# A change to a kernel

A Trainium2 kernel in raw Bass. Each change is traced through the code before it is run; then its result is given, and at the end why.

## The inputs

From the reference program:

~~~python
D_MODEL = 1024
BATCH = 1
SEQ = 256
DEPTH = 2
N_MEM = 256
D_MIX = D_MODEL
D_CONV = D_MIX // 4
D_ATTN = D_MIX // 2
D_SSM = D_MIX // 4
ATTN_HEAD_DIM = 64
ATTN_HEADS = D_ATTN // ATTN_HEAD_DIM
SB_BLOCK = 128
CONV_WIDTH = 31
SSM_GROUP = 16
SSM_GROUPS = D_SSM // SSM_GROUP
SSM_STATE = 64
MEM_HEADS = 4
MEM_HEAD_DIM = D_MODEL // MEM_HEADS
PEER_HEADS = 8
PEER_KEYS = 128
PEER_EXPERTS = PEER_KEYS * PEER_KEYS
PEER_QDIM = 256
PEER_HALF = PEER_QDIM // 2
PEER_TOPK = 16
PEER_CHUNK = 128
D_IN = 2 * D_CONV + 3 * D_ATTN + D_SSM
EPS = 1e-6
kernel_name = 'hybrid_conv_sba_s5_peer_block'
_drawn_inputs = setup_inputs
def setup_inputs(seed: int = 0) -> dict:
    key = jax.random.key(seed)
    ks = iter(jax.random.split(key, 48))
    f32 = jnp.float32
    def nrm(shape, scale):
        return jax.random.normal(next(ks), shape, f32) * scale
    def gain(shape):
        return 1.0 + nrm(shape, 0.02)
    L = DEPTH
    G, P, H = SSM_GROUPS, SSM_STATE, SSM_GROUP
    return {
        'x': nrm((BATCH, SEQ, D_MODEL), 1.0),
        'mem': nrm((BATCH, N_MEM, D_MODEL), 1.0),
        'norm_mix_g': gain((L, D_MODEL)),
        'w_in': nrm((L, D_MODEL, D_IN), D_MODEL ** -0.5),
        'conv_w': nrm((L, CONV_WIDTH, D_CONV), CONV_WIDTH ** -0.5),
        'conv_b': nrm((L, D_CONV), 0.02),
        'conv_ln_g': gain((L, D_CONV)),
        'conv_ln_b': nrm((L, D_CONV), 0.02),
        'ssm_lambda_re': -0.5 + nrm((L, G, P), 0.01),
        'ssm_lambda_im': math.pi * jnp.arange(P, dtype=f32) + nrm((L, G, P), 0.01),
        'ssm_log_dt': jax.random.uniform(next(ks), (L, G), f32, math.log(1e-3), math.log(1e-1)),
        'ssm_b_re': nrm((L, G, P, H), (2.0 * H) ** -0.5),
        'ssm_b_im': nrm((L, G, P, H), (2.0 * H) ** -0.5),
        'ssm_c_re': nrm((L, G, H, P), (2.0 * P) ** -0.5),
        'ssm_c_im': nrm((L, G, H, P), (2.0 * P) ** -0.5),
        'ssm_d': nrm((L, D_SSM), 1.0),
        'ssm_glu_w': nrm((L, D_SSM, D_SSM), D_SSM ** -0.5),
        'ssm_glu_b': nrm((L, D_SSM), 0.02),
        'grp_norm_g': gain((L, D_MIX)),
        'w_out': nrm((L, D_MIX, D_MODEL), D_MIX ** -0.5),
        'norm_mem_g': gain((L, D_MODEL)),
        'mem_norm_g': gain((L, D_MODEL)),
        'w_mq': nrm((L, D_MODEL, D_MODEL), D_MODEL ** -0.5),
        'w_mkv': nrm((L, D_MODEL, 2 * D_MODEL), D_MODEL ** -0.5),
        'w_mo': nrm((L, D_MODEL, D_MODEL), D_MODEL ** -0.5),
        'norm_ffn_g': gain((L, D_MODEL)),
        'peer_wq': nrm((L, D_MODEL, PEER_HEADS * PEER_QDIM), D_MODEL ** -0.5),
        'peer_sub_keys': nrm((L, PEER_HEADS, 2, PEER_KEYS, PEER_HALF), PEER_HALF ** -0.5),
        'peer_u': nrm((L, PEER_EXPERTS, D_MODEL), D_MODEL ** -0.5),
        'peer_v': nrm((L, PEER_EXPERTS, D_MODEL), 0.5),
        'final_norm_g': gain((D_MODEL,)),
    }
def setup_inputs(seed=0):
    import zlib
    import numpy as np
    out = dict(_drawn_inputs(seed))
    spreads = {}
    factors = {'ssm_lambda_re': 7.879,
     'ssm_glu_b': 3.126,
     'norm_mem_g': 3.785,
     'mem_norm_g': 3.515,
     'final_norm_g': 2.763}
    for name, (base, spread) in spreads.items():
        noise = np.random.default_rng([zlib.crc32(name.encode()), seed]).standard_normal(out[name].shape)
        drawn = base * np.exp(spread * noise) if base else spread * noise
        out[name] = __import__('jax').numpy.asarray(drawn.astype(out[name].dtype))
    for name, factor in factors.items():
        out[name] = (out[name] * factor).astype(out[name].dtype)
    return out
~~~

## The kernel

This version passes the check below. Parts that the changes do not touch are left out, as marked.

~~~python
import math
import concourse.bass as bass
from concourse import mybir
from contextlib import ExitStack
F32 = mybir.dt.float32
BF16 = mybir.dt.bfloat16
U32 = mybir.dt.uint32
I32 = mybir.dt.int32
ALU = mybir.AluOpType
ACT = mybir.ActivationFunctionType
AXX = mybir.AxisListType.X
P = 128
S = 256
NC = S // P
D = 1024
KT = D // P
L = 2
M = 256
EPS = 1e-6
CH = 256
CT = CH // P
TAPS = 31
HALO = TAPS - 1
AH, AD = 8, 64
G, GH, GP = 16, 16, 64
ST = G * GP // P
MH, MD = 4, 256
PH, NK, TOP = 8, 128, 16
EXPERTS = NK * NK
BIG = 1e30
GONE = -3e38
MAGIC = 1.5 * 2 ** 23
TURN = 6.2831845
PI2 = (6.28125, 0.0019350051879882812, 3.019916050561733e-07)
BW = 256
LIN = (["u", "val", "gate"] + ["q"] * 2 + ["k"] * 2 + ["v"] * 2 + ["mk"] * 4 + ["mv"] * 4
       + ["out"] * 4 + ["mq"] * 4 + ["mo"] * 4 + ["wq"] * 8)
NLIN = len(LIN)
NBLK = NLIN + 1
FIRST = {s: LIN.index(s) for s in LIN}
PRM, _at = {}, 0
for _n, _w in (("conv_w", CT * TAPS), ("conv_b", 2), ("ln_g", 2), ("ln_b", 2), ("ssm_d", 2), ("glu_b", 2),
               ("grp_g", KT), ("mix_g", KT), ("mem_g", KT), ("memn_g", KT), ("ffn_g", KT), ("lam_re", ST), ("lam_im", ST),
               ("log_dt", ST), ("b", 512), ("c", 512), ("glu_w", 512)):
    PRM[_n] = (_at, _at + _w)
    _at += _w
NPRM = _at
NVEC = PRM["b"][0]
RING = 3
EARLY = 32
WIDE = 10
AHEAD = 1
STAY = 2
POCKET = WIDE + STAY + 2
SLOTS = 9
DIAGS = 4
WARM = 3
TP = P + 1
PER = PH * TOP
NST = L * NC
NG = NST * PER
G0 = 100
BEGIN = [0] + [G0 + PER * i + 4 for i in range(NST - 1)]
LAST = G0 + NG + 8
NEVER = 10 ** 9
LATER = [0] + [5] * (NST - 1)
def att_tick(ci, g, step):
    return BEGIN[ci] + 31 + 4 * g + step if ci else (30, 31, 32, 32, 33, 34, 35, 36)[step] + 3 * g
KEYS_AT = [[15, 15] + [13 + i * 27 // 18 for i in range(2, 14)] + [32, 32, 34, 35, 37, 38] + [40 + i for i in range(8)]
           + [53 + i for i in range(4)],
           [113 + i * 3 // 4 for i in range(32)]]
MIX_AT = [6 + i if i < 6 else 12 + (i - 6) * 3 // 2 for i in range(18)]
MQ_AT = [59 + i * 3 // 2 for i in range(8)]
SSM_LATER = [6, 0, 0, 0]
HEADS = [[0, 1, 2, 3], [5, 0, 7, 6, 1, 4, 2, 3], [0, 1, 2, 3, 4], [7, 0, 1, 2, 6, 5, 3, 4]]
KEPT = [[3, 4], [3, 4]]
POCKETS = [[6, 5], [6, 5]]
WQ_AT = [[89, 91, 93, 95], [94 + i * 5 // 2 for i in range(8)],
         [94 + 4 * i for i in range(5)], [94, 98] + [106 + 8 * i for i in range(6)]]
def late_heads(ci):
    if ci % NC == 0:
        return []
    return [(h, TOP * h - 25) for h in range(PH) if h not in HEADS[ci - 1]]
def turned_anew(ci, h):
    return h == late_heads(ci)[0][0] or (ci, h) == (1, PH - 1)
TAKER = ["vector" if (n < 16 or 104 <= n < 144) and n % 8 in (2, 4, 7)
         or n < NG - PER and 44 <= n % PER < 60 and n % 4 == 2 else "tensor" for n in range(NG)]
TAKEN = [TAKER[:n].count(TAKER[n]) for n in range(NG)]
FINAL = [G0 + PER * (NST - 1) + 14, G0 + PER * NST + 3]
SINGLE = NG - 4
HELD = {2: 8, 3: 7}
SLOT = [n % 7 for n in range(20)] + [(6, 8, 0, 1, 7, 2, 3, 4, 5)[n % 9] for n in range(NG - 20)]
USED = [SLOT[:n].count(SLOT[n]) for n in range(NG)]
def in_slot_before(n):
    return max(k for k in range(n) if SLOT[k] == SLOT[n])
def back(ap):
    (pstep, pn), (step, n) = ap.ap
    return bass.AP(ap.tensor, ap.offset + step * (n - 1), [[pstep, pn], [-step, n]])
def begun(pieces):
    return [[next(p, NEVER), p] for p in pieces]
def go_on(strands, tick):
    for s in strands:
        while s[0] <= tick:
            s[0] = next(s[1], NEVER)
def build(nc, x_d, mem_d, blocks_d, prm_d, rows_d, experts0_d, experts1_d, out_d):
    ctx = ExitStack()
    with ctx:
        def sb(name, shape, dt=F32):
            return ctx.enter_context(nc.sbuf_tensor(name, shape, dt))
        def sem(name):
            return ctx.enter_context(nc.semaphore(name))
        x = sb("x", [P, NC, D])
        slots = sb("slots", [P, SLOTS, 2 * D])
        ring = sb("ring", [P, RING, KT * BW])
        kept = sb("kept", [P, STAY, KT * BW])
        prm = sb("prm", [P, NPRM])
        keys = sb("keys", [P, 2 * PH, NK])
        scores = sb("scores", [P, PH, 2 * NK])
        htok = sb("htok", [P, 2, D])
        T = sb("phasor", [P, ST, 2, TP])
        cneg = sb("cneg", [P, ST, 32])
        kv = sb("kv", [P, KT * BW])
        kT = kv[:, 0:4 * S].rearrange("p (t s) -> p t s", t=4)
        vt = kv[:, 4 * S:].rearrange("p (c n) -> p c n", c=NC)
        memK = sb("memK", [P, KT, M])
        memV = sb("memV", [P, 2, D])
        hT = sb("hT", [P, KT, P])
        W_ = sb("w", [P, 2 * ST * TP])
        pr_ = sb("products", [P, 2048])
        uT = sb("uT", [P, CT, P])
        va = sb("va", [P, CT, P])
        sg = sb("sg", [P, CT, P])
        pad = sb("pad", [P, CT, HALO + P])
        qT = sb("qT", [P, 4, P])
        ident = sb("ident", [P, P])
        mask = sb("mask", [P, P], BF16)
        ident16 = sb("ident16", [P, P], BF16)
        onec = sb("onec", [P, 1])
        zero = sb("zero", [P, 1])
        epsb = sb("epsb", [P, 1])
# ... lines 141 to 191 left out
        W = W_[:, 0:2 * ST * P].rearrange("p (t r s) -> p t r s", t=ST, r=2)
# ... lines 193 to 221 left out
        bank = [ctx.enter_context(nc.psum_tensor(f"bank{i}", [P, 512], F32)) for i in range(8)]
        def prm_of(name):
            a, b = PRM[name]
            return prm[:, a:b]
        def gain(name, i):
            a = PRM[name][0] + i
            return prm[:, a:a + 1]
        Bl = prm_of("b").rearrange("p (a r n) -> p a r n", a=2, r=2)
        Cl = prm_of("c").rearrange("p (t r n) -> p t r n", t=ST, r=2)
        gluw = prm_of("glu_w").rearrange("p (k n) -> p k n", k=CT)
        const_ok = sem("const_ok")
        x_in = [sem(f"x_in{c}") for c in range(NC)]
        mem_in = sem("mem_in")
        prm_in = sem("prm_in")
        mats_in = sem("mats_in")
        keys_in = sem("keys_in")
        rows_in = sem("rows_in")
        loaded = [sem(f"loaded{s}") for s in range(POCKET + 2)]
        arrived = [sem(f"arrived{s}") for s in range(SLOTS)]
        pair_used = sem("pair_used")
        filled = [sem(f"filled{b}") for b in range(8)]
        emptied = [sem(f"emptied{b}") for b in range(8)]
        act_step = sem("act_step")
        warm_ready = sem("warm_ready")
        norm_root = sem("norm_root")
        norm_rs = sem("norm_rs")
        norm_diag = sem("norm_diag")
# ... lines 249 to 260 left out
        conv_root = sem("conv_root")
        turned = sem("turned")
        h_left = sem("h_left")
        h_right = sem("h_right")
# ... lines 265 to 270 left out
        ssm_squared = sem("ssm_squared")
# ... lines 272 to 300 left out
        order, spots, free_at = [], [], {}
        second = []
        stays = {}
        def place(ci, what):
            l, c = divmod(ci, NC)
            h = what - FIRST["wq"]
            if c == 0 and h in KEPT[l]:
                return WIDE + KEPT[l].index(h)
            if c == 0 and h in POCKETS[l]:
                return POCKET + POCKETS[l].index(h)
            if ci == 1 and what < 2:
                return WIDE + STAY + what
            if ci == 1 and what in HELD:
                return place_of_slot(HELD[what])
            r = sum(p < WIDE for p, _ in spots) - sum(l == 0 and c and n in HELD for (l, n), c in zip(order, second))
            if EARLY - 2 * RING <= r < EARLY:
                r += RING if r < EARLY - RING else -RING
            return (r + AHEAD) % WIDE if r < EARLY else (r - EARLY) % RING
        def lain(j):
            p, n = spots[j]
            return spots.index((p, n - 1)) if n else None
        def slot_at(p):
            return 2 + (p - RING + 4) % (WIDE - RING)
        def place_of_slot(s):
            return next(p for p in range(RING, WIDE) if slot_at(p) == s)
        def home(p):
            if p < RING:
                return ring[:, p, :]
            if p < WIDE:
                return slots[:, slot_at(p), :]
            if p < WIDE + STAY:
                return kept[:, p - WIDE, :]
            if p < POCKET:
                return (W_, pr_)[p - WIDE - STAY][:, 0:KT * BW]
            if p == POCKET:
                return kv[:, :]
            return T[:, :, :, :].rearrange("p t r s -> p (t r s)")[:, 0:KT * BW]
        lateT = W_[:, 1024:2048].rearrange("p (t s) -> p t s", t=KT)
        def late_home(ci, h):
            return hT if (ci, h) == (1, PH - 1) else lateT
        block = ctx.enter_context(nc.Block())
        @block.tensor
        def _(eng):
            mm = nc.tensor.matmul
            contents = [0] * 8
            pairs_used = [0]
            def fill(b, name):
                if contents[b]:
                    eng.wait_ge(emptied[b], contents[b])
                turn[name] = (b, contents[b])
                contents[b] += 1
            def read_out(name):
                b, n = turn[name]
                eng.wait_ge(emptied[b], n + 1)
            def take(ci, what, whole=True):
# ... lines 356 to 359 left out
                p = place(ci, what)
                j = len(order)
                spots.append((p, sum(p == q for q, _ in spots)))
                order.append((l, what))
                second.append(c)
                if c == 0 and what >= FIRST["wq"] and (what - FIRST["wq"] in KEPT[l]
                                                       or what - FIRST["wq"] not in HEADS[ci]):
                    stays[l, what] = j
                if whole:
                    eng.wait_ge(loaded[p], 16 * (spots[j][1] + 1))
                return home(p), j
            def free_with(j, b):
                free_at[j] = (filled[b], contents[b])
            def free_alone(j, last):
                last.then_inc(pair_used, 1)
                pairs_used[0] += 1
                free_at[j] = (pair_used, pairs_used[0])
            def half(b, w, src, a, rest=None):
                for k in range(KT):
                    if k == KT // 2 and rest:
                        read_out(rest)
                        if rest == ("mix norm", 1, 0):
                            eng.wait_ge(loaded[spots[0][0]], 16)
                    last = mm(bank[b][:, a * P:(a + 1) * P], w[:, k, a * P:(a + 1) * P], src[:, k, :],
                              start=k == 0, stop=k == KT - 1)
                return last
            def norm_turn(ci, name, src):
                for i in range(2):
                    if i and (name, ci) == ("mix norm", 0):
                        eng.wait_ge(x_right, 1)
                    fill(5 + i, (name, i, ci))
                    for a in range(4):
                        last = nc.tensor.transpose(bank[5 + i][:, a * P:(a + 1) * P],
                                                   src[:, (4 * i + a) * P:(4 * i + a + 1) * P], ident[:, :])
                    last.then_inc(filled[5 + i], 1)
            def warm():
                eng.wait_ge(warm_ready, 1)
                for _ in range(WARM):
                    mm(bank[0][:, :], cands[:, 0:P], cands[:, :], start=True, stop=True)
                for _ in range(2):
                    mm(bank[0][:, 0:P], cands[:, 0:P], cands[:, 0:P], start=True, stop=True)
            def mix_lins(ci):
# ... lines 402 to 410 left out
                for n in range(9):
# ... lines 412 to 428 left out
                    else:
# ... lines 430 to 440 left out
                        else:
                            free_with(j, 3)
                            last.then_inc(filled[3], 1)
            def ssm(ci):
                l, c = divmod(ci, NC)
                at = BEGIN[ci] + SSM_LATER[ci]
                by, bg = (2, 5) if ci == 0 else (7, 2)
                for j in (0, 2):
                    yield at + 9 + 4 * j
                    if j == 0:
                        read_out(("lin", 0, ci))
                        eng.wait_ge(mats_in, 16 * (l + 1))
                    for e in range(2):
                        fill(5 + e, ("drive", j + e, ci))
# ... lines 455 to 462 left out
                for pair in ((0, 1), (2,), (3,)) if ci else ((0, 1), (2, 3)):
                    j = pair[-1]
                    yield at + 27 + 2 * j
                    if pair[0] == 0:
                        fill(by, ("ssm y", ci))
                        eng.wait_ge(cbar_ready, 3 * (l + 1))
                    eng.wait_ge(turned, 2 * (4 * ci + j + 1))
                    for a in range(2):
                        for n in range(4 if ci else 2):
# ... lines 472 to 552 left out
            def group_sums(ci):
# ... lines 554 to 556 left out
                eng.wait_ge(attn_squared, 2 * (ci + 1))
                eng.wait_ge(ssm_squared, CT * (ci + 1))
                for i in range(4):
                    mm(bank[4][:, 0:1], sq[:, 2 + i, :], onec[:, :], start=i == 0, stop=i == 3)
# ... lines 561 to 568 left out
                last.then_inc(filled[7], 1)
            def two_rows(ci, n, src, first, b, start, stop):
                w, j = take(ci, n)
                w = w.rearrange("p (k n) -> p k n", k=2)
# ... lines 573 to 584 left out
            def out_lins(ci):
# ... lines 586 to 588 left out
                for i, (b, first, start, stop, ticks) in enumerate(((2, 2, True, False, (41 + late, 43 + late)),
# ... lines 590 to 598 left out
                    if i == 2:
                        eng.wait_ge(ssm_squared, CT * (ci + 1))
                    if i == 3:
                        eng.wait_ge(conv_squared, CT * (ci + 1))
# ... lines 603 to 662 left out
            def mo_lins(ci):
                l = ci // NC
                at = BEGIN[ci] + LATER[ci]
                for i in range(4):
                    yield at + (73, 76, 79, 82)[i]
                    if i == 0:
                        for d in range(2):
                            fill(2 + d, ("mo", d, ci))
                    if i % 2 == 0:
                        read_out(("mem o", i // 2, ci))
                    for _ in two_rows(ci, FIRST["mo"] + i, moT, 2 * i, 2, i == 0, i == 3):
                        yield at + (74, 77, 80, 83)[i]
            def gain_rows(layer, name, banks=(5, 6)):
                eng.wait_ge(rows_in, 16 * (layer + 1))
                for i in range(2):
                    b = banks[i]
                    fill(b, ("gain", i, name))
                    for a in range(4):
                        k = 4 * i + a
                        last = mm(bank[b][:, a * P:(a + 1) * P], ident[0:KT, k:k + 1].to_broadcast([KT, P]),
                                  gains[:, :], start=True, stop=True)
                    last.then_inc(filled[b], 1)
            def final_gains(c):
                yield FINAL[c] - (3, 19)[c]
                gain_rows(L, ("final", c))
# ... lines 688 to 715 left out
            def half_scores(i):
                name = (("keys a", 0, 0), ("keys b", 0, 0))[i]
                fill(5 + i, name)
                mm(bank[5 + i][:, i * NK:(i + 1) * NK], pqT[:, 0, i, :], keys[:, i, :], start=True, stop=True)\
                    .then_inc(filled[5 + i], 1)
# ... lines 721 to 738 left out
                def scores_of(k):
                    g = heads[k]
                    if k == 0:
                        eng.wait_ge(keys_in, 16 * (l + 1))
                    read_out(("wq", g, ci))
                    b = 5 + k % 2 if ci else (5, 6, 5, 6, 4, 7)[k - 1]
                    fill(b, ("keys", g, ci))
                    for i in range(2):
                        last = mm(bank[b][:, i * NK:(i + 1) * NK], pqT[:, k % 2, i, :], keys[:, 2 * g + i, :],
                                  start=True, stop=True)
                    last.then_inc(filled[b], 1)
# ... lines 750 to 889 left out
            for ci in range(NST):
                strands += [mix_lins(ci), ssm(ci), conv(ci), attention(ci), out_lins(ci), group_sums(ci),
                            mem_part(ci), mem_attention(ci), mo_lins(ci), late_queries(ci), queries(ci)]
            strands = begun(strands + [mem_keys(l) for l in range(L)] + [final_gains(c) for c in range(NC)])
            for tick in range(LAST):
                go_on(strands, tick)
                n = tick - G0 - 2
                if 0 <= n < NG and TAKER[n] == "tensor":
                    add_expert(n)
        @block.sync
        def _(eng):
            def full(name):
                b, n = turn[name]
                eng.wait_ge(filled[b], n + 1)
            def read_out(name):
                b, n = turn[name]
                eng.wait_ge(emptied[b], n + 1)
            nc.sync.dma_start(x[:, 0, :], x_d[0:P, :]).then_inc(x_in[0], 16)
            stage = 0
            issue = [j for j in range(len(order)) if spots[j][0] < POCKET]
            for j in range(len(order)):
                if spots[j][0] >= POCKET:
                    l, p = order[j][0], spots[j][0]
                    first = FIRST["mq"] if p == POCKET else FIRST["out"] + 3
                    behind = max(k for k in range(j) if order[k] == (l, first))
                    issue.insert(issue.index(behind), j)
            for j in [j for j in issue if order[j][0] == 0 and second[j] and order[j][1] in HELD]:
                issue.remove(j)
                issue.insert(next(i for i, k in enumerate(issue) if second[k]), j)
            for j in [j for j in issue if order[j][0] == 0 and WIDE <= spots[j][0] < WIDE + STAY]:
                issue.remove(j)
                issue.insert(next(i for i, k in enumerate(issue) if second[k]), j)
            behind = next(j for j in issue if spots[j][0] == WIDE + STAY + 1)
            at = issue.index(behind)
            issue[at:at + RING] = issue[at + 1:at + RING] + [behind]
            for j in issue:
                l, n = order[j]
                what = LIN[n]
                if what == "u" and j:
                    stage += 1
                    if stage == 2:
                        full(("gain", 1, 1))
                        nc.sync.dma_start(gains[:, :], rows_d[1, :, :]).then_inc(rows_in, 16)
                        full(("keys", HEADS[1][-1], 1))
                        nc.sync.dma_start(keys[:, :, :].rearrange("p t n -> p (t n)"),
                                          blocks_d[NBLK + NLIN, :, :]).then_inc(keys_in, 16)
                if j == 2:
                    nc.sync.dma_start(memX[0][:, :, :], mem_d.rearrange("(m p) d -> p m d", p=P))\
                        .then_inc(mem_in, 16)
                if j == 3:
                    nc.sync.dma_start(gains[:, :], rows_d[0, :, :]).then_inc(rows_in, 16)
                    nc.sync.dma_start(prm[:, NVEC:], prm_d[0, :, NVEC:]).then_inc(mats_in, 16)
                if j == 5:
                    nc.sync.dma_start(x[:, 1, :], x_d[P:S, :]).then_inc(x_in[1], 16)
                if n == FIRST["mo"] and stage == 0:
                    nc.sync.dma_start(keys[:, :, :].rearrange("p t n -> p (t n)"), blocks_d[NLIN, :, :])\
                        .then_inc(keys_in, 16)
                if n == FIRST["mq"] + 2 and stage == 1:
                    read_out(("mem norm", 1, 1))
                    nc.sync.dma_start(prm[:, 0:NVEC], prm_d[1, :, 0:NVEC]).then_inc(prm_in, 16)
                    nc.sync.dma_start(prm[:, NVEC:], prm_d[1, :, NVEC:]).then_inc(mats_in, 16)
                if n == FIRST["wq"] + 2 and stage == 1:
                    full(("mo", 1, 1))
                    nc.sync.dma_start(memX[1][:, :, :], mem_d.rearrange("(m p) d -> p m d", p=P))\
                        .then_inc(mem_in, 16)
                p, _ = spots[j]
                if lain(j) is not None:
                    done, count = free_at[lain(j)]
                    eng.wait_ge(done, count)
                if p == WIDE + STAY:
                    full(("mem t", 1, 0))
                if p == WIDE + STAY + 1:
                    full(("mo", 1, 0))
                if p == POCKET:
                    full(("att o", 1, NC * l + 1))
                if p == POCKET + 1:
                    full(("ssm y", NC * l + 1))
                if j == 0:
                    left = KT * BW // 2
                    nc.sync.dma_start(home(p)[:, 0:left], blocks_d[n, :, 0:left]).then_inc(u_left, 16)
                    nc.sync.dma_start(prm[:, 0:NVEC], prm_d[0, :, 0:NVEC]).then_inc(prm_in, 16)
                    nc.sync.dma_start(home(p)[:, left:], blocks_d[n, :, left:]).then_inc(loaded[p], 16)
                    continue
                nc.sync.dma_start(home(p), blocks_d[l * NBLK + n, :, :]).then_inc(loaded[p], 16)
            full(("gain", 1, NST - 1))
            eng.wait_ge(dot_ready, NG - PER + 4)
            nc.sync.dma_start(gains[:, :], rows_d[L, :, :]).then_inc(rows_in, 16)
            for c in range(NC):
                for i, ready in enumerate((out_left, out_right)):
# ... lines 979 to 981 left out
                    if (c, i) == (0, 0):
                        eng.wait_ge(dot_ready, NG)
                    nc.sync.dma_start(out_d[c * P:(c + 1) * P, i * 512:(i + 1) * 512],
                                      outs[c][:, i * 512:(i + 1) * 512]).then_inc(stored, 16)
            eng.wait_ge(stored, 16 * 2 * NC)
# ... lines 987 to 1024 left out
        def _(eng):
            act = nc.scalar.activation
            own = [0]
            def step(ins):
                own[0] += 1
                ins.then_inc(act_step, 1)
                eng.wait_ge(act_step, own[0])
            def full(name):
                b, n = turn[name]
                eng.wait_ge(filled[b], n + 1)
                return bank[b]
            def done(ins, name):
                ins.then_inc(emptied[turn[name][0]], 1)
            def root_ahead():
                act(ahead[:, :], epsb[:, :], ACT.Sqrt)
            def root_of_x(ci, aside=False):
                c = ci % NC
                step(act(squares1 if aside else squares, x[:, c, :], ACT.Square, accum_out=ss[:, :]))
                act(root[:, :], ss[:, :], ACT.Sqrt, scale=1.0 / D, bias=epsb[:, :]).then_inc(norm_root, 1)
            def with_gains(ci, name, g, i):
                src = full((name, i, ci))
                for a in range(4):
                    last = act(hT[:, 4 * i + a, :], src[:, a * P:(a + 1) * P], ACT.Copy, scale=gain(g, 4 * i + a))
                done(last, (name, i, ci))
            def pair_of(name):
                return full(name)[:, 0:2 * P].rearrange("p (a s) -> p a s", a=2)
# ... lines 1051 to 1108 left out
            def attention(ci):
# ... lines 1110 to 1115 left out
                for step_ in range(5):
# ... lines 1117 to 1136 left out
                    if g >= 0 and g % 2:
# ... lines 1138 to 1144 left out
                        done(last, name)
            def ssm(ci):
                at = BEGIN[ci] + SSM_LATER[ci]
                yield at + 35
# ... lines 1149 to 1160 left out
                for i in range(CT):
                    act(sq[:, 6 + i, :], ys[:, i, :], ACT.Square, scale=1 / 16)
                    act(yT[:, 6 + i, :], ys[:, i, :], ACT.Copy, scale=gain("grp_g", 6 + i)).then_inc(ssm_squared, 1)
            def groups(ci):
                at = BEGIN[ci]
                yield at + (52 if ci else 48)
                name = ("sums", ci)
                done(act(groot[:, 0:2], full(name)[:, 0:2], ACT.Sqrt, bias=epsb[:, :]), name)
                yield at + (52 if ci else 48)
                name = ("conv sum", ci)
                done(act(groot[:, 2:3], full(name)[:, 0:1], ACT.Sqrt, bias=epsb[:, :]), name)
# ... lines 1172 to 1248 left out
                def scores_of(k):
                    g = heads[k]
                    name = ("keys", g, ci)
                    if ci > 1 or ci and g:
                        eng.wait_ge(scores_read, 2 * (PH * (ci - 1) + g))
                    done(act(scores[:, g, :], full(name)[:, 0:2 * NK], ACT.Copy), name)
# ... lines 1255 to 1327 left out
            def phasors(l):
                at = BEGIN[l]
                for n, i in enumerate((1, 0)):
                    yield at + (15 + n if l == 0 else SETUP_TICK[1](ANGLE_OP[1]) + 1)
                    eng.wait_ge(angle_ready, 2 * l + n + 1)
                    act(T[:, :, i, :], T[:, :, i, :], ACT.Sin, scale=TURN).then_inc(phasor_ready, 1)
            def gates():
                for q in range(NST * PH):
# ... lines 1336 to 1343 left out
                    else:
                        act(nbest[:, j, :], best[:, j, 0:1], ACT.Copy, scale=-1.0).then_inc(best_negated, 1)
                        eng.wait_ge(best_negated, q - len(HEADS[0]) + 1)
                        act(gexp[:, j, :], best[:, j, :], ACT.Exp, bias=nbest[:, j, :], accum_out=gsum[:, j, :])\
                            .then_inc(gexp_ready, 1)
# ... lines 1349 to 1366 left out
            def diagonal(n):
                q, k = divmod(n, TOP)
                i = TAKEN[n]
                if i >= DIAGS:
                    eng.wait_ge(slot_used, i - DIAGS + 1)
                act(diag[:, i % DIAGS, :], ident[:, :], ACT.Copy, scale=coef[:, q % 2, k:k + 1])\
                    .then_inc(diag_ready, 1)
# ... lines 1374 to 1410 left out
        def _(eng):
# ... lines 1412 to 1414 left out
            def stt(out, in0, scalar, in1, op0=ALU.mult, op1=ALU.mult):
                return v.scalar_tensor_tensor(out=out, in0=in0, scalar=scalar, in1=in1, op0=op0, op1=op1)
            def did(ins):
                own[0] += 1
                ins.then_inc(v_done, 1)
            def step(ins):
                did(ins)
                eng.wait_ge(v_done, own[0])
            def full(name):
                b, n = turn[name]
                eng.wait_ge(filled[b], n + 1)
                return bank[b]
            def read_out(name):
                b, n = turn[name]
                eng.wait_ge(emptied[b], n + 1)
            def done(ins, name):
                ins.then_inc(emptied[turn[name][0]], 1)
            def sm(i):
                return sp_[:, i, :]
            def exp_small(dst, x_, k, r):
                yield v.tensor_scalar(k, x_, 1.4426950408889634, MAGIC, ALU.mult, ALU.add)
                yield v.tensor_scalar(k, k, -MAGIC, -126.0, ALU.add, ALU.max)
                yield v.tensor_scalar(k, k, 127.0, None, ALU.min)
                yield stt(r, k, -0.693145751953125, x_, ALU.mult, ALU.add)
                yield stt(r, k, -1.428606765330187e-06, r, ALU.mult, ALU.add)
                yield v.tensor_scalar(dst, r, 1.0 / 5040, None, ALU.mult)
                for c in (1.0 / 720, 1.0 / 120, 1.0 / 24, 1.0 / 6, 0.5, 1.0):
                    yield stt(dst, dst, c, r, ALU.add, ALU.mult)
                yield v.tensor_scalar(powi[:, :], k, 127.0, 8388608.0, ALU.add, ALU.mult)
                yield stt(dst, dst, 1.0, powi[:, :].bitcast(F32), ALU.add, ALU.mult)
            lre, lim, dt, ang, turns = sm(0), sm(1), sm(2), sm(3), sm(6)
            uhi, ulo, decay = sm(7), sm(8), sm(9)
            def setup_ops(l):
# ... lines 1448 to 1472 left out
                if l:
                    full(("wq", POCKETS[0][1], 1))
                for q, i in ((0.0, 1), (0.25, 0)):
                    yield v.tensor_scalar(near, phase, q, MAGIC, ALU.add, ALU.add)
                    yield v.tensor_scalar(near, near, -MAGIC, None, ALU.add)
                    stt(T[:, :, i, :], phase, q, near, ALU.add, ALU.subtract).then_inc(angle_ready, 1)
                    eng.wait_ge(angle_ready, 2 * l + 2 - i)
                    yield None
                yield None
                eng.wait_ge(phasor_ready, 2 * (l + 1))
                eng.wait_ge(mats_in, 16 * (l + 1))
                co, si = T[:, :, 0, 1], T[:, :, 1, 1]
                fr, fi = sm(13), sm(14)
                yield v.tensor_tensor(sm(15), decay, co, ALU.mult)
                yield v.tensor_scalar(sm(15), sm(15), -1.0, None, ALU.add)
                yield v.tensor_tensor(sm(16), decay, si, ALU.mult)
                yield v.tensor_tensor(sm(17), lre, lre, ALU.mult)
                yield v.tensor_tensor(sm(18), lim, lim, ALU.mult)
                yield v.tensor_tensor(sm(17), sm(17), sm(18), ALU.add)
                yield v.reciprocal(sm(17), sm(17))
                yield v.tensor_tensor(fr, sm(15), lre, ALU.mult)
                yield v.tensor_tensor(sm(18), sm(16), lim, ALU.mult)
                yield v.tensor_tensor(fr, fr, sm(18), ALU.add)
                yield v.tensor_tensor(fr, fr, sm(17), ALU.mult)
                yield v.tensor_tensor(fi, sm(16), lre, ALU.mult)
                yield v.tensor_tensor(sm(18), sm(15), lim, ALU.mult)
                yield v.tensor_tensor(fi, fi, sm(18), ALU.subtract)
                yield v.tensor_tensor(fi, fi, sm(17), ALU.mult)
                cf, cg = cfg[l]
                yield v.tensor_tensor(cf, Cl[:, :, :, :], fr.unsqueeze(2).unsqueeze(3).to_broadcast([P, ST, 2, 32]),
                                      ALU.mult)
                yield v.tensor_tensor(cg, Cl[:, :, :, :], fi.unsqueeze(2).unsqueeze(3).to_broadcast([P, ST, 2, 32]),
                                      ALU.mult)
                v.tensor_tensor(Cl[:, :, 0, :], cf[:, :, 0, :], cg[:, :, 1, :], ALU.subtract).then_inc(cbar_ready, 1)
                v.tensor_tensor(cneg[:, :, :], cg[:, :, 1, :], cf[:, :, 0, :], ALU.subtract).then_inc(cbar_ready, 1)
                stt(Cl[:, :, 1, :], cg[:, :, 0, :], -1.0, cf[:, :, 1, :], ALU.mult, ALU.subtract)\
                    .then_inc(cbar_ready, 1)
            def setup(l):
                at = BEGIN[l]
                n = 0
                yield at + SETUP_TICK[l](0)
                if l == 0:
                    eng.wait_ge(const_ok, CONSTS)
                eng.wait_ge(prm_in, 16 * (l + 1))
                for ins in setup_ops(l):
                    if ins is not None:
                        step(ins)
                    n += 1
                    yield at + SETUP_TICK[l](n)
            def norms(ci):
                l, c = divmod(ci, NC)
# ... lines 1524 to 1558 left out
            def mem_norm(l):
                if l == 0:
                    yield BEGIN[l] + 8
                    eng.wait_ge(mem_in, 16)
                    for m in range(2):
                        v.tensor_tensor_reduce(out=htok[:, 0, :], in0=memX[0][:, m, :], in1=memX[0][:, m, :],
                                               scale=1.0, scalar=0.0, op0=ALU.mult, op1=ALU.add,
                                               accum_out=mss[:, m:m + 1]).then_inc(mem_squared, 1)
                        eng.wait_ge(mem_squared, m + 1)
                yield BEGIN[l] + (9 if l == 0 else 99)
                eng.wait_ge(mem_root, l + 1)
                v.reciprocal(mrs[:, :], mroot[:, :]).then_inc(mem_rs, 1)
            def ssm(ci):
                l, c = divmod(ci, NC)
                at = BEGIN[ci] + SSM_LATER[ci]
                def scan(t, i):
                    a = 0.0 if c == 0 else ini[:, t, i:i + 1]
                    return v.tensor_tensor_scan(W[:, t, i, :], decay[:, t:t + 1].to_broadcast([P, P]), W[:, t, i, :],
                                                a, ALU.mult, ALU.add)
# ... lines 1578 to 1597 left out
                for j in range(4):
# ... lines 1599 to 1614 left out
                    for i in range(2):
# ... lines 1616 to 1619 left out
                        else:
                            ins.then_inc(turned, 1)
                    if ci == 0:
                        eng.wait_ge(v_done, own[0])
                        a, b = pr[:, j % 2, 0, :, :, :], pr[:, j % 2, 1, :, :, :]
                        v.tensor_tensor(a[:, :, 0, :], a[:, :, 0, :], b[:, :, 1, :], ALU.subtract).then_inc(turned, 1)
                        v.tensor_tensor(a[:, :, 1, :], a[:, :, 1, :], b[:, :, 0, :], ALU.add).then_inc(turned, 1)
                yield at + 34
                name = ("ssm y", ci)
# ... lines 1629 to 1636 left out
            def conv(ci):
# ... lines 1638 to 1646 left out
                read_out(("lin", 2, ci))
                v.tensor_tensor(pad[:, :, HALO:], va[:, :, :], sg[:, :, :], ALU.mult).then_inc(padded, 1)
                before = ci * (CT * TAPS - 1)
                for n in range(CT * TAPS):
# ... lines 1651 to 1822 left out
            def last_eight(i, src):
                ins = v.match_replace(cur2[:, i, :], tops[:, i, 0:8], src, GONE)
                ins.then_inc(emptied[turn["keys " + "ab"[i], 0, 0][0]], 1)
                read_out(("keys " + "ab"[i], 0, 0))
                yield v.max(tops[:, i, 8:16], cur2[:, i, :])
                yield None
                yield v.max_index(topi[:, i, 8:16], tops[:, i, 8:16], cur2[:, i, :])
                yield None
# ... lines 1831 to 1847 left out
            def dot_of(n):
                q, k = divmod(n, TOP)
                ph = n // PER
                s = SLOT[n]
                eng.wait_ge(arrived[s], 16 * (USED[n] + 1))
                v.tensor_tensor_reduce(out=slots[:, s, 0:D], in0=slots[:, s, 0:D], in1=htok[:, ph % 2, :],
                                       scale=1.0, scalar=0.0, op0=ALU.mult, op1=ALU.add,
                                       accum_out=dot[:, q % 2, k:k + 1]).then_inc(dot_ready, 1)
            def gate_factor(q):
                j = q % 2
                eng.wait_ge(gexp_ready, q + 1)
                v.reciprocal(ginv[:, j, :], gsum[:, j, :]).then_inc(gate_ready, 1)
            def add_slot(n):
                q, k = divmod(n, TOP)
                xs = x[:, n // PER % NC, :]
                eng.wait_ge(coef_ready, n + 1)
                if TAKEN[n]:
                    eng.wait_ge(slot_added, TAKEN[n])
                stt(xs, slots[:, SLOT[n], D:2 * D], coef[:, q % 2, k:k + 1], xs, ALU.mult, ALU.add)\
                    .then_inc(slot_added, 1)
# ... lines 1868 to 1882 left out
            def add_last_right():
                eng.wait_ge(slot_used, TAKER.count("tensor"))
                xs = x[:, NC - 1, 512:]
                v.tensor_tensor(xs, bank[1][:, :], xs, ALU.add).then_inc(x_added, 1)
# ... lines 1887 to 1907 left out
            for ci in range(NST):
                strands += [norms(ci), attention(ci), ssm(ci), conv(ci), mixed(ci), mem_attention(ci)]
            for l in range(L):
                strands += [setup(l), mem_norm(l)]
# ... lines 1912 to 1928 left out
CONSTS = 11
BEST_OP = 8
def route_tick(q, n):
    if q == 0:
        return 94
    if q == 1:
        return G0 + (n - 1) * 3 // 4
    if q == PH * (NST - 1) or q % PH not in HEADS[q // PH]:
        return G0 + TOP * (q - 1) + 1 + (n - 1) // 2
    return G0 + TOP * (q - 1) - 6 + (n - 1)
SETUP_TICK = [lambda n: 2 if n < 6 else 5 if n < 16 else 6 + n // 8 if n < 56 else 20, lambda n: 71 + n // 3 if n < 49 else 98 + (n - 49) // 3 if n < 56 else 102 + (n - 56) // 4]
ANGLE_OP = (51, 54)
def kernel(**inputs):
    import numpy as np
    import concourse.bacc as bacc
    from concourse import mybir
    from concourse.bass_utils import run_bass_kernel_spmd as run
    a = {k: np.asarray(v) for k, v in inputs.items()}
    def tiles(w):
        return np.swapaxes(w.reshape(*w.shape[:-1], -1, P), -1, -2)
    w = a["w_in"]
    o = 2 * CH
    qw, kw, vw = (w[:, :, o + i * 512:o + (i + 1) * 512] for i in range(3))
    def columns(*ws):
        m = np.concatenate(ws, axis=2)
        n = m.shape[2] // BW
        return m.reshape(L, KT, P, n, BW).transpose(0, 3, 2, 1, 4).reshape(L, n, P, KT * BW)
    def wide(m):
        n = m.shape[2] // 512
        return m.reshape(L, 2, KT // 2, P, n, 512).transpose(0, 4, 1, 3, 2, 5).reshape(L, 2 * n, P, KT * BW)
    def rows(m):
        return m.reshape(L, KT // 2, 2, P, D).transpose(0, 1, 3, 2, 4).reshape(L, KT // 2, P, 2 * D)
    keys = a["peer_sub_keys"].transpose(0, 4, 1, 2, 3).reshape(L, 1, P, 2 * PH * NK)
    blocks = [columns(w[:, :, o + 3 * 512:], w[:, :, 0:CH], w[:, :, CH:2 * CH], qw, kw), wide(vw),
              columns(a["w_mkv"][:, :, 0:D]), wide(a["w_mkv"][:, :, D:2 * D]),
              rows(a["w_out"]), columns(a["w_mq"]), rows(a["w_mo"]), columns(a["peer_wq"]), keys]
    blocks = np.ascontiguousarray(np.concatenate(blocks, axis=1)).reshape(L * NBLK, P, KT * BW)
    b = np.stack([a["ssm_b_re"], a["ssm_b_im"]], 1).reshape(L, 2, 2, 4, 2, GP, GH)
    bd = np.zeros((L, 4, 2, GH, 2, 2, 2, GP), np.float32)
    c = np.stack([a["ssm_c_re"], a["ssm_c_im"]], 1).reshape(L, 2, ST, 2, GH, GP)
    cd = np.zeros((L, 2, GP, ST, 2, 2, GH), np.float32)
    for g in range(2):
        bd[:, :, g, :, :, :, g, :] = b[:, :, :, :, g].transpose(0, 3, 5, 2, 1, 4)
        cd[:, g, :, :, :, g, :] = c[:, :, :, g].transpose(0, 4, 2, 1, 3)
    parts = {
        "b": bd.reshape(L, P, 512), "c": cd.reshape(L, P, 512),
        "glu_w": a["ssm_glu_w"].reshape(L, CT, P, CH).transpose(0, 2, 1, 3).reshape(L, P, 512),
        "conv_w": a["conv_w"].reshape(L, TAPS, CT, P).transpose(0, 3, 2, 1).reshape(L, P, CT * TAPS),
        "conv_b": tiles(a["conv_b"]), "ln_g": tiles(a["conv_ln_g"]), "ln_b": tiles(a["conv_ln_b"]),
        "ssm_d": tiles(a["ssm_d"]), "glu_b": tiles(a["ssm_glu_b"]), "grp_g": tiles(a["grp_norm_g"]),
        "mix_g": tiles(a["norm_mix_g"]), "mem_g": tiles(a["norm_mem_g"]), "memn_g": tiles(a["mem_norm_g"]),
        "ffn_g": tiles(a["norm_ffn_g"]),
        "lam_re": tiles(a["ssm_lambda_re"].reshape(L, G * GP)),
        "lam_im": tiles(a["ssm_lambda_im"].reshape(L, G * GP)),
        "log_dt": tiles(np.repeat(a["ssm_log_dt"], GP, axis=1)),
    }
    prm = np.ascontiguousarray(np.concatenate([parts[n] for n in PRM], axis=2))
    gains = np.concatenate([a["norm_ffn_g"], a["final_norm_g"][None]], axis=0)
    gains = np.ascontiguousarray(gains.reshape(L + 1, KT, P))
    experts = np.concatenate([a["peer_u"], a["peer_v"]], axis=2)
    arrays = {"x_rows": np.ascontiguousarray(a["x"][0]), "mem_rows": np.ascontiguousarray(a["mem"][0]),
              "w_blocks": blocks, "small": prm, "gain_rows": gains}
    for l in range(L):
        arrays[f"expert_rows{l}"] = np.ascontiguousarray(experts[l])
    nc = bacc.Bacc("TRN2", target_bir_lowering=False, num_devices=1, dynamic_dma_scratch_size=4096)
    args = [nc.dram_tensor(n, v.shape, mybir.dt.from_np(v.dtype), kind="ExternalInput").ap()
            for n, v in arrays.items()]
    out = nc.dram_tensor("out_rows", (S, D), mybir.dt.float32, kind="ExternalOutput").ap()
    build(nc, *args, out)
    got = run(nc, [arrays], core_ids=[0]).results[0]["out_rows"]
    return np.ascontiguousarray(got.reshape(1, S, D))
~~~

## The check

Each version is built for the chip and then run in the instruction-level simulator with its race detector on. The run must end, and the outputs must be finite and agree with the reference within bounds. A version can fail by a data race, a semaphore race, a deadlock, NaN or inf, wrong values, a read of memory that it has not written, or a refusal by the build. The simulator fills memory that was never written with NaN and refuses most reads of bytes that still belong to an earlier tile. The race detector takes semaphore waits and drains, with what follows from them, as order. Queue order serves between TensorE's matmuls and transposes, except in the row-tile case below; on another engine it does not order a compute instruction's write after an earlier compute instruction's read, whatever the distance. It also counts as data races, when nothing orders them, two engines on one PSUM bank and 32-partition quadrant, reads included; two matmuls from different row tiles of one tiling mode into one bank and quadrant; and two Pool instructions in which different Q7 cores both read or both write the same 16 partitions, the cores being counted from each operand's start partition. A wait on an engine's compute instruction covers its earlier compute instructions. Most reads of SBUF or PSUM bytes last written under another tensor's name are refused, padding included.

## Change 1, to the kernel above

~~~diff
--- before.py
+++ after.py
@@ -47,9 +47,9 @@
 NPRM = _at
 NVEC = PRM["b"][0]
 RING = 3
-EARLY = 32
+EARLY = 31
 WIDE = 10
-AHEAD = 1
+AHEAD = 2
 STAY = 2
 POCKET = WIDE + STAY + 2
 SLOTS = 9
@@ -72,11 +72,11 @@
 MIX_AT = [6 + i if i < 6 else 12 + (i - 6) * 3 // 2 for i in range(18)]
 MQ_AT = [59 + i * 3 // 2 for i in range(8)]
 SSM_LATER = [6, 0, 0, 0]
-HEADS = [[0, 1, 2, 3], [5, 0, 7, 6, 1, 4, 2, 3], [0, 1, 2, 3, 4], [7, 0, 1, 2, 6, 5, 3, 4]]
-KEPT = [[3, 4], [3, 4]]
-POCKETS = [[6, 5], [6, 5]]
+HEADS = [[0, 1, 2, 3], [4, 0, 5, 7, 6, 1, 2, 3], [0, 1, 2, 3], [7, 0, 1, 4, 6, 5, 2, 3]]
+KEPT = [[2, 3], [2, 3]]
+POCKETS = [[6, 4, 5], [6, 4, 5]]
 WQ_AT = [[89, 91, 93, 95], [94 + i * 5 // 2 for i in range(8)],
-         [94 + 4 * i for i in range(5)], [94, 98] + [106 + 8 * i for i in range(6)]]
+         [94 + 4 * i for i in range(4)], [94, 98] + [106 + 8 * i for i in range(6)]]
 def late_heads(ci):
     if ci % NC == 0:
         return []
@@ -113,7 +113,7 @@
         slots = sb("slots", [P, SLOTS, 2 * D])
         ring = sb("ring", [P, RING, KT * BW])
         kept = sb("kept", [P, STAY, KT * BW])
-        prm = sb("prm", [P, NPRM])
+        prm = sb("prm", [P, NPRM + 2 * CT * P])
         keys = sb("keys", [P, 2 * PH, NK])
         scores = sb("scores", [P, PH, 2 * NK])
         htok = sb("htok", [P, 2, D])
@@ -127,8 +127,8 @@
         hT = sb("hT", [P, KT, P])
         W_ = sb("w", [P, 2 * ST * TP])
         pr_ = sb("products", [P, 2048])
-        uT = sb("uT", [P, CT, P])
-        va = sb("va", [P, CT, P])
+        uT = prm[:, NPRM:NPRM + CT * P].rearrange("p (t s) -> p t s", t=CT)
+        va = prm[:, NPRM + CT * P:].rearrange("p (t s) -> p t s", t=CT)
         sg = sb("sg", [P, CT, P])
         pad = sb("pad", [P, CT, HALO + P])
         qT = sb("qT", [P, 4, P])
@@ -236,7 +236,7 @@
         mats_in = sem("mats_in")
         keys_in = sem("keys_in")
         rows_in = sem("rows_in")
-        loaded = [sem(f"loaded{s}") for s in range(POCKET + 2)]
+        loaded = [sem(f"loaded{s}") for s in range(POCKET + 3)]
         arrived = [sem(f"arrived{s}") for s in range(SLOTS)]
         pair_used = sem("pair_used")
         filled = [sem(f"filled{b}") for b in range(8)]
@@ -334,7 +334,9 @@
                 return (W_, pr_)[p - WIDE - STAY][:, 0:KT * BW]
             if p == POCKET:
                 return kv[:, :]
-            return T[:, :, :, :].rearrange("p t r s -> p (t r s)")[:, 0:KT * BW]
+            if p == POCKET + 1:
+                return T[:, :, :, :].rearrange("p t r s -> p (t r s)")[:, 0:KT * BW]
+            return prm[:, NVEC:NVEC + KT * BW]
         lateT = W_[:, 1024:2048].rearrange("p (t s) -> p t s", t=KT)
         def late_home(ci, h):
             return hT if (ci, h) == (1, PH - 1) else lateT
@@ -938,7 +940,7 @@
                         .then_inc(mem_in, 16)
                 if j == 3:
                     nc.sync.dma_start(gains[:, :], rows_d[0, :, :]).then_inc(rows_in, 16)
-                    nc.sync.dma_start(prm[:, NVEC:], prm_d[0, :, NVEC:]).then_inc(mats_in, 16)
+                    nc.sync.dma_start(prm[:, NVEC:NPRM], prm_d[0, :, NVEC:]).then_inc(mats_in, 16)
                 if j == 5:
                     nc.sync.dma_start(x[:, 1, :], x_d[P:S, :]).then_inc(x_in[1], 16)
                 if n == FIRST["mo"] and stage == 0:
@@ -947,8 +949,10 @@
                 if n == FIRST["mq"] + 2 and stage == 1:
                     read_out(("mem norm", 1, 1))
                     nc.sync.dma_start(prm[:, 0:NVEC], prm_d[1, :, 0:NVEC]).then_inc(prm_in, 16)
-                    nc.sync.dma_start(prm[:, NVEC:], prm_d[1, :, NVEC:]).then_inc(mats_in, 16)
-                if n == FIRST["wq"] + 2 and stage == 1:
+                if (l, n) == (1, FIRST["mk"]):
+                    full(("wq", POCKETS[0][2], 1))
+                    nc.sync.dma_start(prm[:, NVEC:NPRM], prm_d[1, :, NVEC:]).then_inc(mats_in, 16)
+                if n == FIRST["wq"] + 1 and stage == 1:
                     full(("mo", 1, 1))
                     nc.sync.dma_start(memX[1][:, :, :], mem_d.rearrange("(m p) d -> p m d", p=P))\
                         .then_inc(mem_in, 16)
@@ -963,7 +967,9 @@
                 if p == POCKET:
                     full(("att o", 1, NC * l + 1))
                 if p == POCKET + 1:
-                    full(("ssm y", NC * l + 1))
+                    eng.wait_ge(turned, 2 * 4 * (NC * l + 2))
+                if p == POCKET + 2:
+                    eng.wait_ge(ssm_squared, CT * (NC * l + 2))
                 if j == 0:
                     left = KT * BW // 2
                     nc.sync.dma_start(home(p)[:, 0:left], blocks_d[n, :, 0:left]).then_inc(u_left, 16)
@@ -1480,7 +1486,6 @@
                     yield None
                 yield None
                 eng.wait_ge(phasor_ready, 2 * (l + 1))
-                eng.wait_ge(mats_in, 16 * (l + 1))
                 co, si = T[:, :, 0, 1], T[:, :, 1, 1]
                 fr, fi = sm(13), sm(14)
                 yield v.tensor_tensor(sm(15), decay, co, ALU.mult)
@@ -1499,6 +1504,7 @@
                 yield v.tensor_tensor(fi, fi, sm(18), ALU.subtract)
                 yield v.tensor_tensor(fi, fi, sm(17), ALU.mult)
                 cf, cg = cfg[l]
+                eng.wait_ge(mats_in, 16 * (l + 1))
                 yield v.tensor_tensor(cf, Cl[:, :, :, :], fr.unsqueeze(2).unsqueeze(3).to_broadcast([P, ST, 2, 32]),
                                       ALU.mult)
                 yield v.tensor_tensor(cg, Cl[:, :, :, :], fi.unsqueeze(2).unsqueeze(3).to_broadcast([P, ST, 2, 32]),
@@ -1936,7 +1942,7 @@
     if q == PH * (NST - 1) or q % PH not in HEADS[q // PH]:
         return G0 + TOP * (q - 1) + 1 + (n - 1) // 2
     return G0 + TOP * (q - 1) - 6 + (n - 1)
-SETUP_TICK = [lambda n: 2 if n < 6 else 5 if n < 16 else 6 + n // 8 if n < 56 else 20, lambda n: 71 + n // 3 if n < 49 else 98 + (n - 49) // 3 if n < 56 else 102 + (n - 56) // 4]
+SETUP_TICK = [lambda n: 2 if n < 6 else 5 if n < 16 else 6 + n // 8 if n < 56 else 20, lambda n: 71 + n // 3 if n < 49 else 98 + (n - 49) // 3 if n < 56 else 102 + (n - 56) // 4 if n < 71 else 109 + (n - 71) // 2]
 ANGLE_OP = (51, 54)
 def kernel(**inputs):
     import numpy as np
~~~

### Trace

1. The hunks in order.
- `EARLY` 32→31 and `AHEAD` 1→2 change `place`.
- `HEADS`, `KEPT`, `POCKETS` and `WQ_AT` change: heads 2 and 3 are kept, heads 6, 4, 5 go to three pockets, and layer 1 now has four early heads.
- `prm` grows by 2·CT·P = 512 floats, and `uT` and `va` become views of it.
- `loaded` gains a semaphore.
- `home` gains `POCKET + 2` = `prm[:, NVEC:NVEC+2048]`.
- The matrix DMA stops at `NPRM`. Layer 1's copy moves to `(1, FIRST["mk"])` behind `full(("wq", 5, 1))`.
- The memX reload moves from `wq+2` to `wq+1`.
- The T pocket waits on `turned`, and the new pocket waits on `ssm_squared`.
- The vector wait on `mats_in` moves down, and `SETUP_TICK[1]` gains a tail.

2. Space and bounds. b, c and glu_w take 3·512 = 1536 floats, so `NPRM - NVEC` = 1536. With the 512 new ones the tail is 2048 = `KT*BW`. The pocket view ends exactly at the end of `prm`. SBUF is unchanged, as `uT` and `va` took 256 floats each. `uT` is `NPRM..NPRM+255` and `va` the rest, each split t=2, s=128. The sizes close.

3. Semaphore indices. Places run to `POCKET + 2` = 16, and `range(POCKET + 3)` gives 0..16. `home` sends 14 to `kv`, 15 to `T`, 16 to `prm`. This closes.

4. Does the `prm` pocket overwrite live data? In layer 0 the wait is `ssm_squared` ≥ 2·(0+2) = 4. Its last increment is ACT's yT copy of chunk 1, after it reads `ys`. That follows the drive matmuls on Bl, the output ones on Cl and the GLU. The last reader under the name `va` is the vector product into `pad`; conv's tick is left out, so its order against the `ys` work is not fully visible. No fault is shown.

5. Does layer 1's matrix DMA overwrite head 5 too soon? `full(("wq", 5, 1))` covers chunk 1's matmuls with head 5, and the late use for chunk 0 precedes them in TensorE order. New `uT` and `va` values of chunk 2 come out of banks filled later still. Those rewrites are ordered.

6. Moved `mats_in` wait. The operations it now trails read T, decay, lre and lim. These are phasor results and small values. The first read of `Cl` is the `cf` product, directly after the wait. TensorE has its own `mats_in` wait before the drive. This closes.

7. memX reload. Head 2 is now kept, so chunk 1 need not fetch it again and `wq+2` in stage 1 would not serve. Head 1 is neither kept nor in a pocket, and it is fetched in chunk 1. The condition fires there, behind `full(("mo", 1, 1))`. This is consistent.

8. T pocket wait. `turned` rises by two per j, so chunks 0 and 1 give 2·4·2 = 16. The argument `2*4*(NC*l+2)` is 16 in layer 0 and 32 in layer 1. The turning is the last use of T that the printed lines show in chunk 1, so the value is right as protection.

9. Where does the queue put that wait? For each pocket, `first` is `out+3` when p is not `POCKET`, and `behind = max(k for k in range(j) if order[k] == (l, first))`. Only entries taken before j count. This places the load before chunk 1's `out+3` only if the pocket head is taken after it.

10. Old numbers. Place `POCKET + 1` held head 5, whose late tick is 16·5−25 = 55. `out_lins` starts at `41 + late`. The row groups go out+1, then later ones, with i == 2 waiting for `ssm_squared`, hence rows 6 and 7, which are `out+3`. Chunk 1's attention strand ends near 31+12+7 = 50. So `out+3` is taken between about 44 and 55, before head 5. `behind` was chunk 1's `out+3`.

11. New numbers. Place `POCKET + 1` now holds head 4, because `POCKETS[0].index(4)` = 1. Head 4 is not in `HEADS[0]`, so it is a late head with tick 16·4−25 = 39. The first `out` block of chunk 1 is taken at 41 or later and `out+3` later still. If both strands count from `BEGIN[1]` = 104, head 4 is taken at 143 and `out+3` at 147 or more. The base in `late_queries` is left out. A check comes from `route_tick(4, 1)` = 100+48+1 = 149: the vector queue needs head 4's scores there, so its query must stand near 143, before the end of attention at about 154. Unless the hidden base is larger, `range(j)` excludes chunk 1's `out+3`.

12. The consequence. `max` then returns chunk 0's `out+3`. The issue list has head 4's T load ahead of chunk 0's `out+3`, and on SP `eng.wait_ge(turned, 16)` stands before both. At that time `turned` can reach only 8. Chunk 0's `take` of `out+3` waits on `loaded`, which SP has not issued. TensorE blocks in chunk 0's output product, so it never reaches chunk 1's drive matmuls at ticks past 104. The vector engine then cannot turn chunk 1, and 16 never comes. The cycle is SP → vector → TensorE → SP.

13. Head 5 in the `prm` pocket has tick 55, as before, so its `behind` is chunk 1's `out+3`. Head 6 has tick 71 and its `mq` begins at 64, also as before. Layer 1 repeats head 4's problem with `turned` ≥ 32.

14. `place` with `EARLY` 31: r < 31 uses ten places, and the swap band is 25 ≤ r < 31. The number of taken blocks depends on left-out lines. A poor assignment could add another stall, but nothing printed shows one.

15. Weighing. Data protection at the new pocket, the bounds and the moved waits hold as far as printed. The outstanding fault is the queue position of head 4's T load, which would be met in chunk 0 on every schedule. It rests on the unseen base of the late ticks, so some chance of passing remains. The forecast is a deadlock.

Verdict before the run: it deadlocks (chance of passing: 38 in 100).

### Result

The version deadlocked.

~~~text
DeadlockException: Deadlock detected!
simulate(): machine quiescent with 21 timeline(s) still parked — deadlock:
  Core 0: SP waits for DVE, DVE waits for PE, PE waits for SP.
  Core 0: SP is stuck at I-4609 (DMACopy, kernel.py:979): turned (Sem169) is 8 and must be >= 16. DVE I-11295 (TensorTensor, kernel.py:1623) would add 1, but comes 256 instructions after I-10912, where DVE is stuck; 23 more instructions would add to it.
  Core 0: DVE is stuck at I-10912 (EventSemaphore, just before kernel.py:1422): filled5 (Sem140) is 6 and must be >= 7. PE I-475 (Matmult, kernel.py:577) would add 1, but comes 2 instructions after I-473, where PE is stuck; 48 more instructions would add to it.
  Core 0: PE is stuck at I-473 (Matmult, kernel.py:577): loaded0 (Sem108) is 16 and must be >= 32. SP I-4611 (DMACopy, kernel.py:979) would add 16, but comes 1 instruction after I-4609, where SP is stuck; 26 more instructions would add to it.
  Core 0: PL is stuck at I-4857 (RegisterMove, just before kernel.py:1026): idx_ready (Sem188) is 0 and must be >= 1. DVE I-10972 (TensorScalarPtr, kernel.py:1422) would add 1, but comes 35 instructions after I-10912, where DVE is stuck; 33 more instructions would add to it.
  Core 0: ACT
~~~

## Trying a fix

Steps 10 to 12 found it. SP is stuck at 8 of `turned` ≥ 16, PE at `loaded0` 16 of 32, DVE at `filled5` 6 of 7: head 4's T load stands ahead of chunk 0's `out+3`. The repair must place that load in chunk 1, without needing an earlier `out+3` take; layer 1 needs the same.

~~~diff
--- before.py
+++ after.py
@@ -914,5 +914,6 @@
                     l, p = order[j][0], spots[j][0]
                     first = FIRST["mq"] if p == POCKET else FIRST["out"] + 3
-                    behind = max(k for k in range(j) if order[k] == (l, first))
+                    behind = (next(k for k in issue if k > j) if p == POCKET + 1
+                              else max(k for k in range(j) if order[k] == (l, first)))
                     issue.insert(issue.index(behind), j)
             for j in [j for j in issue if order[j][0] == 0 and second[j] and order[j][1] in HELD]:
~~~

The T load now stands in take order, after chunk 1's mix blocks and likely before its `out+1`. TensorE waits for `turned` 16 at tick 137 and likely takes head 4 at 139 or 143, so SP's wait needs nothing queued behind it. Layer 1 repeats this with 32. The risks are hidden: other readers of T, `va` or `uT` under the pockets, and the new head order. Passing is more likely than not. Chance of passing: 74 in 100.

The patched version deadlocked.

~~~text
DeadlockException: Deadlock detected!
simulate(): machine quiescent with 55 timeline(s) still parked — deadlock:
  core 0 I-13865: parked on SemWait { wait: SyncWait { sync_type: semaphore, id: 148, ant_name: Some("emptied5"), wait_mode: sem_ge_imm, wait_value: Some(54), wait_reg: None }, receive_overhead_ns: 7 }
  core 0 I-13866: parked on DeviceAcquire { device: Engine { engine: DVE, component: WAIT_STAGE }, role: OTHER, parts: DeviceParts { mask: 65535, mode: 0 } }
  core 0 I-13868: parked on DeviceAcquire { device: Engine { engine: DVE, component: WAIT_STAGE }, role: OTHER, parts: DeviceParts { mask: 65535, mode: 0 } }
  core 0 I-13870: parked on DeviceAcquire { device: Engine { engine: DVE, component: WAIT_STAGE }, role: OTHER, parts: DeviceParts { mask: 65535, mode: 0 } }
[cut]
~~~

### A second try, on top of the first

The first fault is gone: DVE now stops at `emptied5` ≥ 54, one another fault hid. The printed message is cut; it names neither line nor partner. The wait is likely DVE's read of scores for head 2 in chunk 3. `HEADS[3]` moved that head to index 6, so `WQ_AT[3]` queries it at 360+138 = 498, with bank 5+6%2 = 5. `route_tick(26, 1)` is 100+400−6 = 494. TensorE's `add_expert` before 498 needs `diag_ready` from ScalarE, which waits for `coef_ready` and so for `dot_ready` from the DVE queue, which closes the cycle. Head 3, at 506 against 510, is as tight; it had 498. A repair must put head 2 back at index 3 and head 3 at 6. Heads 6 and 4 then keep the old ticks of `kv` and `T`; head 5 can go last, as its route starts at 542.

~~~diff
--- before.py
+++ after.py
@@ -73,5 +73,5 @@
 MQ_AT = [59 + i * 3 // 2 for i in range(8)]
 SSM_LATER = [6, 0, 0, 0]
-HEADS = [[0, 1, 2, 3], [4, 0, 5, 7, 6, 1, 2, 3], [0, 1, 2, 3], [7, 0, 1, 4, 6, 5, 2, 3]]
+HEADS = [[0, 1, 2, 3], [4, 0, 5, 7, 6, 1, 2, 3], [0, 1, 2, 3], [7, 0, 1, 2, 6, 4, 3, 5]]
 KEPT = [[2, 3], [2, 3]]
 POCKETS = [[6, 4, 5], [6, 4, 5]]
~~~

Head 2 is queried at 474 for its route at 494, head 3 at 498 for 510, both as in the passing kernel; head 4 at 490 for 526 and head 5 at 506 for 542 have room. All eight heads still occur once, and pockets and kept blocks stay resident, so no load moves. The risks are that the cut wait is another one, or a race at `prm`, `uT` or `va` hidden by the deadlock. Chance of passing: 77 in 100.

The patched version passed the check.

The run confirms both edits together, not each alone; the patched version was not run on a chip. They cure both cycles, but `out+1` and `out+2` now likely queue behind the `turned` wait. The `max` remains for the other pockets. Head 3 is not "as tight": 506 precedes 510, while 498 follows 494. Nor "must" head 2 take index 3: index 4 is 482. The DVE and `add_expert` waits were inferred from left-out lines.

## Why change 1 failed

SP waits in program order, so a wait ahead of a load that its own increments need never ends. In the passing kernel head 5 held the T pocket, and its late tick, 55, let `max` find chunk 1's `out+3`.

The second fault follows the same rule on the vector queue. The engines are woven by ticks, and nothing checks that a head's query in `WQ_AT` precedes its route in `route_tick`. If the route stands first, the vector queue waits for scores whose query likely lies behind expert sums that need later vector work. So a head's scores must not need vector work that is queued behind its route; a query tick that leaves room before the route is how this kernel secures that.

Before the change `HEADS[3]` gave head 2 the query tick 474 against its route at 494. Layer 0's reordered row still leaves room: in `HEADS[1]`, head 0 is queried at 200 for 206 as before, and head 1 at 210, two ticks later than before, for 222. The first stop came in layer 0 and hid this fault of layer 1.

The first cycle is printed in full and is made of real semaphore waits, so a chip would hang too (not run). The second message shows only one wait, on `emptied5`; the rest of that cycle is inferred, and if it is as described a chip would hang there as well.

The trace in hindsight. The forecast of the first stop was right, and by the real cause. Step 11 decided it, with step 12 giving the cycle.

Step 11 rested on the base of the late ticks, which is left out, and step 10 on the left-out middle of `out_lins`; the result bears both out. Step 13's layer 1 repeat, `turned` ≥ 32, was not run unpatched; the patched version's selection covers both layers.

The trace listed the new `HEADS` in step 1 but did not set `WQ_AT` against `route_tick`, so the second fault went unseen. The doubts of steps 4 and 14, the `va` reader and the `EARLY` 31 placement, are settled for the checker: the patched version keeps those lines.

To carry over. When a change gives a prefetch slot to an item that is used earlier, recompute where the load lands in the issue queue. Check that every wait put before it can be met without the loads queued behind it. When it reorders items, compare each one's new producing tick with its consumer's tick.
